# A change to a kernel

A Trainium2 kernel in Tile for eight cores. Each change is traced through the code before it is run; then its result is given, and at the end why.

## The inputs

From the reference program:

~~~python
D_MODEL = 1024
BATCH = 1
SEQ = 512
DEPTH = 2
D_SSD = D_MODEL
SSD_HEADDIM = 64
SSD_HEADS = D_SSD // SSD_HEADDIM
SSD_GROUPS = 4
SSD_HPG = SSD_HEADS // SSD_GROUPS
D_STATE = 128
SSD_CONV = 4
CHUNK = 128
D_FOX = D_MODEL
FOX_HEADDIM = 64
FOX_HEADS = D_FOX // FOX_HEADDIM
Q_BLOCK = 128
D_MIX = D_SSD + D_FOX
EVEN_SIZES = (D_MIX, D_SSD + 2 * SSD_GROUPS * D_STATE, SSD_HEADS, D_FOX, D_FOX, D_FOX, FOX_HEADS)
EVEN_IN = D_MIX + D_SSD + 2 * SSD_GROUPS * D_STATE + SSD_HEADS + 3 * D_FOX + FOX_HEADS
D_CONV = 2 * D_MODEL
CONV_WIDTH = 31
ODD_IN = 3 * D_CONV
N_EVEN = (DEPTH + 1) // 2
N_ODD = DEPTH // 2
EPS = 1e-6
kernel_name = "hybrid_ssd_fox_conformer_trunk"
_drawn_inputs = setup_float32
def setup_float32(seed: int = 0) -> dict:
    key = jax.random.key(0)
    ks = jax.random.split(key, 20)
    f32 = jnp.float32
    def nrm(k, shape, scale):
        return jax.random.normal(k, shape, f32) * scale
    def gain(k, shape):
        return 1.0 + 0.02 * jax.random.normal(k, shape, f32)
    ne, no = N_EVEN, N_ODD
    x = jax.random.normal(ks[0], (BATCH, SEQ, D_MODEL), f32)
    dt0 = jnp.exp(jax.random.uniform(ks[5], (ne, SSD_HEADS), f32, minval=math.log(1e-3), maxval=math.log(1e-1)))
    e_dt_bias = dt0 + jnp.log(-jnp.expm1(-dt0))
    e_a_log = jnp.log(jax.random.uniform(ks[6], (ne, SSD_HEADS), f32, minval=1.0, maxval=16.0))
    return {
        "x": x,
        "e_norm_pre": gain(ks[1], (ne, D_MODEL)),
        "e_w_in": nrm(ks[2], (ne, D_MODEL, EVEN_IN), D_MODEL ** -0.5),
        "e_conv_w": nrm(ks[3], (ne, SSD_CONV, D_SSD + 2 * SSD_GROUPS * D_STATE), SSD_CONV ** -0.5),
        "e_conv_b": nrm(ks[4], (ne, D_SSD + 2 * SSD_GROUPS * D_STATE), 0.02),
        "e_dt_bias": e_dt_bias,
        "e_a_log": e_a_log,
        "e_d_skip": 1.0 + 0.1 * jax.random.normal(ks[7], (ne, SSD_HEADS), f32),
        "e_fgate_b": jax.random.uniform(ks[8], (ne, FOX_HEADS), f32, minval=1.0, maxval=6.0),
        "e_ssd_norm": gain(ks[9], (ne, D_SSD)),
        "e_w_out": nrm(ks[10], (ne, D_MIX, D_MODEL), D_MIX ** -0.5),
        "e_norm_post": gain(ks[11], (ne, D_MODEL)),
        "o_norm_pre": gain(ks[12], (no, D_MODEL)),
        "o_w_in": nrm(ks[13], (no, D_MODEL, ODD_IN), D_MODEL ** -0.5),
        "o_conv_w": nrm(ks[14], (no, CONV_WIDTH, D_CONV), CONV_WIDTH ** -0.5),
        "o_conv_b": nrm(ks[15], (no, D_CONV), 0.02),
        "o_ln_g": gain(ks[16], (no, D_CONV)),
        "o_ln_b": nrm(ks[17], (no, D_CONV), 0.02),
        "o_w_out": nrm(ks[18], (no, D_CONV, D_MODEL), D_CONV ** -0.5),
        "o_norm_post": gain(ks[19], (no, D_MODEL)),
    }
def setup_float32(seed=0):
    import zlib
    import numpy as np
    out = dict(_drawn_inputs(seed))
    spreads = {}
    factors = {'e_ssd_norm': 3.458,
     'e_norm_post': 3.323,
     'o_norm_pre': 3.273,
     'o_ln_g': 14.768,
     'o_ln_b': 14.382,
     'o_norm_post': 17.001,
     'o_conv_b': 6.22}
    for name, (base, spread) in spreads.items():
        noise = np.random.default_rng([zlib.crc32(name.encode()), seed]).standard_normal(out[name].shape)
        drawn = base * np.exp(spread * noise) if base else spread * noise
        out[name] = __import__('jax').numpy.asarray(drawn.astype(out[name].dtype))
    for name, factor in factors.items():
        out[name] = (out[name] * factor).astype(out[name].dtype)
    return out
def setup_inputs():
    return {k: jnp.asarray(v).astype(jnp.bfloat16) for k, v in setup_float32(0).items()}
~~~

## The kernel

This version passes the check below. Parts that the changes do not touch are left out, as marked.

~~~python
import numpy as np
import ml_dtypes
from concourse import mybir
import concourse.bass as bass
from concourse.replica_groups import get_cc_xor_peer_info
BF = mybir.dt.bfloat16
F32 = mybir.dt.float32
ACT = mybir.ActivationFunctionType
ALU = mybir.AluOpType
AX = mybir.AxisListType
MESH = ("core_a", "core_b", "hbm")
NEG = -1e30
EPS = 1e-6
def input_shard_spec():
    return {
        "e_dt_bias": (None, MESH),
        "e_a_log": (None, MESH),
        "e_d_skip": (None, MESH),
        "e_fgate_b": (None, MESH),
        "o_conv_w": (None, None, MESH),
        "o_conv_b": (None, MESH),
    }
def _const_table():
    p = np.arange(128)[:, None]
    f = np.arange(128)[None, :]
    ident = (p == f) * 1.0
    tri = (p <= f) * 1.0
    mask_e = np.where(p > f, NEG, 0.0)
    mask_s = np.where(f > p, NEG, 0.0)
    anti = (p + np.arange(40)[None, :] == 33) * 1.0
    delta = (p % 32 == np.arange(32)[None, :]) * 1.0
    sel = np.zeros((128, 128))
    sel[64:66, 0] = 1.0
    sel[66:68, 1] = 1.0
    return np.concatenate([ident, tri, sel, np.ones((128, 128)), mask_e, mask_s, anti, delta], axis=1).astype(ml_dtypes.bfloat16)
def kernel(tc, ins, outs):
    nc = tc.nc
    V, S, T, P, SP = nc.vector, nc.scalar, nc.tensor, nc.gpsimd, nc.sync
    G = [list(range(8))]
    out = outs[0]
    ctab = nc.inline_tensor(_const_table(), name="ctab")
    pairm = nc.inline_tensor(((np.arange(128)[:, None] % 64 == np.arange(128)[None, :] % 64) / 1024.0).astype(np.float32), name="pairm")
    with tc.sbuf_pool(name="sb", bufs=1) as sb, tc.psum_pool(name="ps", bufs=7) as pp, tc.psum_pool(name="pw", bufs=1) as pw, tc.manual_schedule():
        def st(shape, dt=BF, name=None, tag=None):
            return sb.tile(shape, dt, name=name) if tag is None else sb.tile(shape, dt, name=name, tag=tag)
        def ps(dt=F32, n=512, parts=128):
            return pp.tile([parts, n], dt, tag="bank", name="bank")
# ... lines 48 to 57 left out
        warm = pw.tile([128, 512], F32, tag="w", name="warm")
        def fill(n, w_=None):
            for _ in range(n):
                T.matmul((w_ or warm)[:], lhsT=wz[:, 0:128], rhs=wz[:], start=True, stop=True)
        fill(7)
        idt = st([128, 128], name="idt")
        S.dma_start(out=idt[:], in_=ctab[:, 0:128])
        vecs = st([8, 128], name="vecs")
        P.dma_start(out=vecs[:], in_=ins["e_norm_pre"][0].rearrange("(r c) -> r c", c=128))
        xt = [st([128, 1024], name=f"xt{i}", tag=f"xt{i}") for i in range(4)]
        for i in range(4):
            (SP, SP, S, S)[i].dma_start(out=xt[i][:], in_=ins["x"][0, i * 128:(i + 1) * 128, :])
        pid = nc.sync.partition_id()
        grp = pid // 2
        ident = idt[:]
        cst = st([128, 712], name="cst")
        tri = cst[:, 0:128]
        sel = cst[64:68, 128:130]
        ones = cst[:, 256:384]
        mask_e = cst[:, 384:512]
        mask_s = cst[:, 512:640]
        anti = cst[:, 640:680]
        delta = cst[:, 680:712]
        w1f = st([128, 8224], name="w1", tag="big")
        w1 = w1f[:, 0:8224].rearrange("p (k e) -> p k e", k=8)
        wi = ins["e_w_in"][0].rearrange("(k p) e -> p k e", p=128)
        C_Q, C_K, C_ZF, C_ZS, C_X, C_BC, C_V = [i * 128 for i in (0, 1, 2, 3, 4, 5, 7)]
        def ldw(dst, src):
            SP.dma_start(out=w1[:, :, dst:dst + 128], in_=wi[:, :, bass.ds(src, 128)])
        ldw(C_Q, pid * 128 + 4112)
        ldw(C_BC, grp * 128 + (pid % 2) * 512 + 3072)
        cw = ins["e_conv_w"][0]
        cb = ins["e_conv_b"]
        vecc = st([10, 128], name="vecc")
        for j, off in enumerate((pid * 128, grp * 128 + (pid % 2) * 512 + 1024)):
            SP.dma_start(out=vecc[4 * j:4 * j + 4, :], in_=cw[:, bass.ds(off, 128)])
            SP.dma_start(out=vecc[8 + j:9 + j, :], in_=cb[:, bass.ds(off, 128)])
        ldw(C_V, pid * 128 + 6160)
        with nc.allow_non_contiguous_dma(reason="two gate columns per core"):
            SP.dma_start(out=w1[:, :, 1024:1026], in_=wi[:, :, bass.ds(pid * 2 + 4096, 2)])
            SP.dma_start(out=w1[:, :, 1026:1028], in_=wi[:, :, bass.ds(pid * 2 + 7184, 2)])
        ldw(C_K, pid * 128 + 5136)
        SP.dma_start(out=cst[:], in_=ctab[:, 128:840])
        cw2 = st([31, 256], name="cw2")
        SP.dma_start(out=cw2[:], in_=ins["o_conv_w"][0])
        ldw(C_X, pid * 128 + 2048)
        ldw(C_ZF, pid * 128 + 1024)
        ldw(C_ZS, pid * 128)
        vecl = st([42, 128], name="vecl")
        SP.dma_start(out=vecl[0:8, :], in_=ins["e_norm_post"][0].rearrange("(r c) -> r c", c=128))
        SP.dma_start(out=vecl[8:16, :], in_=ins["o_norm_pre"][0].rearrange("(r c) -> r c", c=128))
        SP.dma_start(out=vecl[16:24, :], in_=ins["e_ssd_norm"][0].rearrange("(r c) -> r c", c=128))
        SP.dma_start(out=vecl[24:40, :], in_=ins["o_ln_g"][0].rearrange("(r c) -> r c", c=128))
        SP.dma_start(out=vecl[40:42, :], in_=ins["o_conv_b"][0].rearrange("(r c) -> r c", c=128))
        dsk = st([128, 1], name="dsk")
        for h in range(2):
            SP.dma_start(out=dsk[h * 64:(h + 1) * 64, :], in_=ins["e_d_skip"][0, h:h + 1].partition_broadcast(64))
        pb = st([128, 4], name="pb")
        P.dma_start(out=pb[:, 0:2], in_=ins["e_dt_bias"][0].partition_broadcast(128))
# ... lines 117 to 119 left out
        xm = st([64, 1024], name="xm")
        SP.dma_start(out=xm[:], in_=ins["x"][0, bass.ds(pid * 64, 64), :])
        wo1 = st([128, 16, 1024], name="wo1", tag="wo1")
        wo1s = ins["e_w_out"][0].rearrange("(t p) d -> p t d", p=128)
        SP.dma_start(out=wo1[:, 8:12, :], in_=wo1s[:, 8:12, :])
        gbr = st([1, 2048], name="gbr")
        SP.dma_start(out=gbr[:], in_=ins["o_ln_b"][0:1, :])
        gpe = st([128, 512], name="gpe")
        for h in range(2):
            SP.dma_start(out=gpe[h * 64:(h + 1) * 64, :], in_=ins["o_norm_post"][0, h * 512:(h + 1) * 512].partition_broadcast(64))
        prm = st([128, 128], F32, name="prm")
        SP.dma_start(out=prm[:], in_=pairm[:, :])
        w2 = st([128, 8, 768], name="w2")
        w2s = ins["o_w_in"][0].rearrange("(k p) e -> p k e", p=128)
        epst = st([128, 1], F32, name="epst")
        V.memset(epst[:], EPS)
        o256 = st([128, 128], name="o256")
        V.memset(o256[:], 1.0 / 256)
        o1024 = st([128, 128], name="o1024")
        V.memset(o1024[:], 1.0 / 1024)
        o2048 = st([128, 128], name="o2048")
        V.memset(o2048[:], 1.0 / 2048)
        xbc = st([128, 2, 515], name="xbc")
        V.memset(xbc[:, :, 0:3], 0.0)
        ctok = st([128, 4, 68], name="ctok")
        V.memset(ctok[:], 0.0)
        hbuf = st([128, 8, 136], name="hbuf")
        V.memset(hbuf[:, :, 0:8], 0.0)
        coef = st([128, 4], F32, name="coef")
        V.memset(coef[:, 2:4], -1.0)
        S.preload_act_table_set("natural_log_exp_and_others")
        for i in range(2):
            P.memset(xall[i][:], 0.0)
        with tc.collective(replica_groups=G, sems=14,
                           shared_outs=[t_[:] for t_ in (y8, o8, ua[0], ua[1], c8[0], c8[1], z8[0], z8[1], r2a, bct, xall[0], xall[1])]) as cc:
            pv = ps(BF, 1024)
            T.transpose(pv[:, 0:8], vecs[0:8, :], ident[0:8, 0:8])
            vT = st([128, 60], F32, name="vT")
            V.tensor_copy(vT[:, 0:8], pv[:, 0:8])
            gx = st([128, 8, 128], name="gx", tag="gx")
            V.tensor_copy(gx[:], vT[:, 0:8].unsqueeze(2).broadcast_to([128, 8, 128]))
            uT = st([128, 8, 512], name="uT", tag="u8")
            junk = st([128, 1024], name="junk")
            ss = st([128, 4], F32, name="ss")
            def xpose(t):
                pxT = ps(BF, 1024)
                for d in range(8):
                    T.transpose(pxT[:, d * 128:(d + 1) * 128], xt[t][:, d * 128:(d + 1) * 128], ident)
                V.tensor_tensor(out=uT[:, :, t * 128:(t + 1) * 128], in0=pxT[:].rearrange("p (d c) -> p d c", d=8), in1=gx[:], op=ALU.mult)
                S.activation(junk[:], xt[t][:], ACT.Square, accum_out=ss[:, t:t + 1])
            pq = None
            def qtile(t):
                for k in range(8):
                    T.matmul(pq[:, t * 128:(t + 1) * 128], lhsT=w1[:, k, C_Q:C_Q + 128], rhs=uT[:, k, t * 128:(t + 1) * 128], start=(t == 0 and k == 0), stop=(k == 7), skip_group_check=True)
            for t in range(4):
                xpose(t)
# ... lines 176 to 180 left out
            pv2 = ps(BF, 1024)
            T.transpose(pv2[:, 0:10], vecc[:, :], ident[0:10, 0:10])
            V.tensor_copy(vT[:, 50:60], pv2[:, 0:10])
            vH = st([128, 10], F32, name="vH")
            V.tensor_scalar(out=vH[:], in0=vT[:, 50:60], scalar1=0.5, scalar2=None, op0=ALU.mult)
            dgx = st([128, 5, 128], name="dgx")
            P.tensor_scalar(out=dgx[:, 4, :], in0=ident, scalar1=vT[:, 58:59], scalar2=32.0, op0=ALU.mult, op1=ALU.mult)
            for k in range(4):
                P.tensor_scalar(out=dgx[:, k, :], in0=ident, scalar1=vH[:, k:k + 1], scalar2=None, op0=ALU.mult)
            lg = st([128, 4], F32, name="lg")
            S.activation(lg[:], ss[:], ACT.Ln, bias=epst[:], scale=1.0 / 1024)
# ... lines 192 to 196 left out
            V.tensor_copy(rsh[:], rs[:])
            V.tensor_tensor(out=rsl[:], in0=rs[:], in1=rsh[:], op=ALU.subtract)
            V.tensor_scalar(out=coef[:, 0:2], in0=coef[:, 0:2], scalar1=-1.0, scalar2=None, op0=ALU.mult)
            def projk(p_, col, ks):
                for k in ks:
                    T.matmul(p_[:], lhsT=w1[:, k, col:col + 128], rhs=uT[:, k, :], start=(k == 0), stop=(k == 7))
            def proj(col):
                p_ = ps()
                projk(p_, col, range(8))
                return p_
            pBC = ps()
            projk(pBC, C_BC, range(5))
            prb = ps()
            for t in range(4):
                for i, r_ in enumerate((rsh, rsl)):
                    T.matmul(prb[:, t * 128:(t + 1) * 128], lhsT=r_[:, t:t + 1].broadcast_to([128, 128]), rhs=ident, start=(t == 0 and i == 0), stop=(i == 1), skip_group_check=True)
            projk(pBC, C_BC, range(5, 8))
            rbc = st([128, 512], F32, name="rbc", tag="gx")
            S.copy(rbc[:], prb[:])
            V.tensor_tensor(out=xbc[:, 1, 3:515], in0=pBC[:], in1=rbc[:], op=ALU.mult)
            a_ = [st([128, 512], F32, name=f"a{k}", tag=f"xt{k}") for k in range(4)]
            def tap(k):
                if k == 0:
                    S.activation(a_[0][:], xbc[:, 1, 0:512], ACT.Identity, bias=vH[:, 9:10], scale=vH[:, 4:5])
                else:
                    S.mul(a_[k][:], xbc[:, 1, k:k + 512], vH[:, 4 + k:5 + k])
# ... lines 223 to 225 left out
            qT = st([128, 512], name="qT")
            V.scalar_tensor_tensor(out=qT[:], in0=pq[:], scalar=0.125, in1=rbc[:], op0=ALU.mult, op1=ALU.mult)
            pvd = [ps() for _ in range(2)]
            vtok = st([128, 4, 128], name="vtok")
            raw = st([128, 4, 4], F32, name="raw")
            rawf = raw[:].rearrange("p t c -> p (t c)")
            def pvs(t):
                return pvd[t // 2][:, (t % 2) * 132:(t % 2) * 132 + 132]
            for t in range(4):
                for k in range(8):
                    T.matmul(pvs(t), lhsT=uT[:, k, t * 128:(t + 1) * 128], rhs=w1[:, k, C_V:C_V + 132], start=(k == 0 and t % 2 == 0), stop=(k == 7), skip_group_check=True)
            for t in range(4):
                V.scalar_tensor_tensor(out=raw[:, t, :], in0=pvs(t)[:, 128:132], scalar=rs[:, t:t + 1], in1=pb[:], op0=ALU.mult, op1=ALU.add)
            V.tensor_scalar(out=raw[:, :, 2:4], in0=raw[:, :, 2:4], scalar1=-1.0, scalar2=None, op0=ALU.mult)
            ab = st([128, 16], F32, name="ab")
            V.scalar_tensor_tensor(out=ab[:], in0=rawf, scalar=-1.0, in1=rawf, op0=ALU.mult, op1=ALU.max)
# ... lines 242 to 245 left out
            P.tensor_tensor(out=a_[0][:], in0=a_[0][:], in1=a_[2][:], op=ALU.add)
            pk = proj(C_K)
            sp = st([128, 4, 4], F32, name="sp")
            V.scalar_tensor_tensor(out=sp[:].rearrange("p t c -> p (t c)"), in0=rawf, scalar=0.0, in1=ab[:], op0=ALU.max, op1=ALU.add)
            da = st([128, 4, 4], F32, name="da")
            V.tensor_tensor(out=da[:], in0=sp[:], in1=coef[:].unsqueeze(1).broadcast_to([128, 4, 4]), op=ALU.mult)
            dah = st([128, 4, 4], name="dah")
            dal = st([128, 4, 4], name="dal")
            V.tensor_copy(dah[:], da[:])
            V.tensor_tensor(out=dal[:], in0=da[:], in1=dah[:], op=ALU.subtract)
            lsp = st([128, 4, 2], F32, name="lsp")
            V.tensor_scalar(out=lsp[:], in0=sp[:, :, 0:2], scalar1=1e-30, scalar2=None, op0=ALU.max)
            S.activation(lsp[:], lsp[:], ACT.Ln)
            for t in range(4):
# ... lines 260 to 263 left out
            pcs = pw.tile([128, 512], F32, tag="w", name="pcs")
            for i, m_ in enumerate((tri, ones)):
                for j, d_ in enumerate((dhf, dlf)):
                    T.matmul(pcs[:, 16 * i:16 + 16 * i], lhsT=m_, rhs=d_, start=(i == 0 and j == 0), stop=(j == 1), skip_group_check=True)
            cs = st([128, 2, 4, 4], F32, name="cs")
            V.tensor_copy(cs[:].rearrange("p a t c -> p (a t c)"), pcs[:, 0:32])
            nck = st([128, 4, 2], F32, name="nck")
            pre = st([128, 4, 2], F32, name="pre")
            V.tensor_copy(pre[:, 1, :], cs[:, 1, 0, 2:4])
            V.tensor_tensor(out=pre[:, 2, :], in0=pre[:, 1, :], in1=cs[:, 1, 1, 2:4], op=ALU.add)
            V.tensor_tensor(out=pre[:, 3, :], in0=pre[:, 2, :], in1=cs[:, 1, 2, 2:4], op=ALU.add)
            V.tensor_scalar(out=nck[:, 0, :], in0=cs[:, 0, 0, 2:4], scalar1=-1.0, scalar2=None, op0=ALU.mult)
            V.scalar_tensor_tensor(out=nck[:, 1:4, :], in0=cs[:, 0, 1:4, 2:4], scalar=-1.0, in1=pre[:, 1:4, :], op0=ALU.mult, op1=ALU.subtract)
            V.tensor_copy(ctok[:, :, 0:33:32], nck[:])
            V.tensor_tensor(out=ctok[:, :, 1:34:32], in0=nck[:], in1=ctok[:, :, 0:33:32], op=ALU.subtract)
            V.tensor_copy(ctok[:, :, 64:67:2], cs[:, 0, :, 0:2])
            V.tensor_tensor(out=ctok[:, :, 65:68:2], in0=cs[:, 0, :, 0:2], in1=ctok[:, :, 64:67:2], op=ALU.subtract)
            dd = st([128, 4, 2], F32, name="dd")
            V.tensor_tensor(out=dd[:], in0=cs[:, 1, :, 0:2], in1=cs[:, 0, :, 0:2], op=ALU.subtract)
            ncs = st([128, 4, 2], F32, name="ncs")
            V.tensor_tensor(out=ncs[:], in0=lsp[:], in1=cs[:, 0, :, 0:2], op=ALU.subtract)
            E, R = [], []
            pe = [None, None]
            def erow(h, n=512):
                pe[h] = ps()
                T.matmul(pe[h][:, 0:n], lhsT=sel[:, h:h + 1].broadcast_to([4, 128]), rhs=crow[64:68, 512 - n:512], start=True, stop=(n < 512), skip_group_check=True)
            def emask(h):
                T.matmul(pe[h][:].rearrange("p (t c) -> p t c", t=4), lhsT=ident, rhs=mask_e.unsqueeze(1).broadcast_to([128, 4, 128]), start=False, stop=True, skip_group_check=True)
                e_ = st([128, 512], name=f"E{h}")
                for t in range(4):
                    S.activation(e_[:, t * 128:(t + 1) * 128], pe[h][:, t * 128:(t + 1) * 128], ACT.Exp, bias=ncs[:, t, h:h + 1])
                E.append(e_)
            def rexp(h):
                erow(h, 384)
                r_ = st([128, 384], name=f"R{h}")
                S.activation(r_[:], pe[h][:, 0:384], ACT.Exp)
                R.append(r_)
            S.activation(dd[:], dd[:], ACT.Exp)
            dec = st([128, 4, 2], F32, name="dec")
            S.activation(dec[:], cs[:, 1, :, 0:2], ACT.Exp)
            pX = ps()
            projk(pX, C_X, range(8))
            pcr = ps(BF, 1024)
            for t in range(4):
                T.transpose(pcr[0:68, t * 128:(t + 1) * 128], ctok[:, t, :], ident)
            crow = st([68, 512], name="crow")
            V.tensor_copy(crow[:], pcr[0:68, 0:512])
            kT = st([128, 512], name="kT")
            V.tensor_tensor(out=kT[:], in0=pk[:], in1=rbc[:], op=ALU.mult)
            pZF = pw.tile([128, 512], F32, tag="w", name="pZF")
            projk(pZF, C_ZF, range(4))
            S.activation(a_[1][:], a_[0][:], ACT.Tanh)
            mine = st([128, 512], name="mine")
            V.scalar_tensor_tensor(out=mine[:], in0=a_[1][:], scalar=1.0, in1=a_[0][:], op0=ALU.add, op1=ALU.mult)
            for arm in tc.SwitchCoreId([mybir.EngineType.Pool], n=128):
                for x_ in range(2):
                    peer = get_cc_xor_peer_info(arm.logical, x_)
                    cc.remote_dma(bct[:, arm.logical % 2, :], mine[:], remote_sem=cc.sems[9], pid=peer.peer_pid, routing_id=peer.peer_routing_id, dma_engine_mask=peer.peer_dma_mask)
            cc.wait_inc(cc.sems[9], 32, acquire=[bct[:]])
            BT, CT = bct[:, 0, :], bct[:, 1, :]
            for i in (3, 0, 1):
# ... lines 325 to 328 left out
            emask(1)
            V.tensor_tensor(out=xbc[:, 0, 3:515], in0=pX[:], in1=rbc[:], op=ALU.mult)
            w1s = st([128, 4, 2], F32, name="w1s")
            V.tensor_tensor(out=w1s[:], in0=dd[:], in1=sp[:, :, 0:2], op=ALU.mult)
# ... lines 333 to 340 left out
            rinv = st([128, 4, 2], F32, name="rinv")
            Pq = [[None] * 2 for _ in range(4)]
            pT = [[None] * 2 for _ in range(4)]
            def s1mm(ts):
                bk = {(t, h): ps() for t in ts for h in range(2)}
                for t in ts:
                    N = (t + 1) * 128
                    for h in range(2):
                        T.matmul(bk[t, h][:, 0:N], lhsT=qT[h * 64:h * 64 + 64, t * 128:N], rhs=kT[h * 64:h * 64 + 64, 0:N], start=True, stop=False, skip_group_check=True)
                for t in ts:
                    N = (t + 1) * 128
                    for h in range(2):
                        T.matmul(bk[t, h][:, 0:N], lhsT=ones[h * 32:h * 32 + 2, :], rhs=crow[h * 32:h * 32 + 2, 0:N], start=False, stop=False, skip_group_check=True)
                for t in ts:
                    N = (t + 1) * 128
                    for h in range(2):
                        T.matmul(bk[t, h][:, N - 128:N], lhsT=ident, rhs=mask_s, start=False, stop=True, skip_group_check=True)
                return bk
            def s1soft(ts, bk):
                for t in ts:
                    N = (t + 1) * 128
                    for h in range(2):
                        V.tensor_reduce(out=nmx[:, t, h:h + 1], in_=bk[t, h][:, 0:N], axis=AX.X, op=ALU.max, negate=True)
                        Pq[t][h] = st([128, N], name=f"P{t}{h}")
                        S.activation(Pq[t][h][:], bk[t, h][:, 0:N], ACT.Exp, bias=nmx[:, t, h:h + 1], accum_out=rsum[:, t, h:h + 1])
            def s1(ts):
                s1soft(ts, s1mm(ts))
            def pnorm(t):
                V.reciprocal(rinv[:, t, :], rsum[:, t, :])
                for h in range(2):
                    V.tensor_scalar(out=Pq[t][h][:], in0=Pq[t][h][:], scalar1=rinv[:, t, h:h + 1], scalar2=None, op0=ALU.mult)
            def ptr(t, eng):
                n = (t + 1) * 128
                p_ = ps(BF, 1024)
                for h in range(2):
                    for j in range(t + 1):
                        T.transpose(p_[:, h * n + j * 128:h * n + (j + 1) * 128], Pq[t][h][:, j * 128:(j + 1) * 128], ident)
                b_ = st([128, 2 * n], name=f"pT{t}")
                for h in range(2):
                    pT[t][h] = b_[:, h * n:(h + 1) * n]
                if eng is V:
                    V.tensor_copy(b_[:], p_[:, 0:2 * n])
                else:
                    S.copy(b_[:], p_[:, 0:2 * n])
            s1((3,))
            bk2 = s1mm((2,))
            pcX = ps()
            T.matmul(pcX[:], lhsT=dgx[:, 4, :], rhs=wz[:], start=True, stop=False)
            for k in range(4):
                T.matmul(pcX[:], lhsT=dgx[:, k, :], rhs=xbc[:, 0, k:k + 512], start=False, stop=(k == 3))
            S.activation(a_[2][:], pcX[:], ACT.Tanh)
            s1soft((2,), bk2)
            pnorm(3)
            s1((1, 0))
            xs = st([128, 512], name="xs")
            xsT = xs[:]
            V.scalar_tensor_tensor(out=xsT, in0=a_[2][:], scalar=1.0, in1=pcX[:], op0=ALU.add, op1=ALU.mult)
            pnorm(2)
            projk(pZF, C_ZF, range(4, 8))
            ptr(3, S)
            dgk = st([128, 128], name="dgk")
            P.tensor_scalar(out=dgk[:], in0=ident, scalar1=dsk[:], scalar2=None, op0=ALU.mult)
            ptk = ps(BF, 1024)
            for t in range(4):
                T.transpose(ptk[:, t * 128:(t + 1) * 128], xsT[:, t * 128:(t + 1) * 128], ident)
            for t in range(3):
                T.transpose(ptk[:, 512 + t * 128:512 + (t + 1) * 128], BT[:, t * 128:(t + 1) * 128], ident)
            xd = st([128, 4, 2, 64], name="xd")
            xdd = st([128, 6, 2, 64], name="xdd")
            V.tensor_copy(xd[:].rearrange("p t h c -> p (t h c)"), ptk[:, 0:512])
            btok = st([128, 3, 128], name="btok")
            S.copy(btok[:].rearrange("p t c -> p (t c)"), ptk[:, 512:896])
            for t, a0, n in ((0, 0, 3), (1, 3, 2), (2, 5, 1)):
                P.tensor_tensor(out=xdd[:, a0:a0 + n], in0=xd[:, t].unsqueeze(1).broadcast_to([128, n, 2, 64]), in1=w6[:, a0:a0 + n, :].unsqueeze(3).broadcast_to([128, n, 2, 64]), op=ALU.mult)
            pnorm(1)
            pnorm(0)
            pcb = ps()
            for t in range(4):
                sl = slice(t * 128, (t + 1) * 128)
                T.matmul(pcb[:, sl], lhsT=BT[:, sl], rhs=CT[:, sl], start=(t == 0), stop=True, skip_group_check=True)
            ptr(2, V)
            rexp(0)
# ... lines 423 to 428 left out
            zft = junk[:, 0:512]
            V.tensor_tensor(out=zft, in0=pZF[:], in1=rbc[:], op=ALU.mult)
            cbs = st([128, 512], name="cbs")
            S.copy(cbs[:], pcb[:])
# ... lines 433 to 439 left out
            for h in range(2):
                g_ = st([128, 512], name=f"G{h}")
                V.tensor_tensor(out=g_[:], in0=cbs[:], in1=E[h][:], op=ALU.mult)
                Gm.append(g_)
            pst = ps()
            for o, ix in enumerate(((0,), (1, 3), (2, 4, 5))):
                for n, i in enumerate(ix):
                    T.matmul(pst[:, o * 128:(o + 1) * 128], lhsT=btok[:, n, :], rhs=xdd[:, i].rearrange("p h c -> p (h c)"), start=(o == 0), stop=(n == len(ix) - 1), skip_group_check=True)
            Hs = st([128, 3, 128], name="Hs")
            H = [Hs[:, i, :] for i in range(3)]
            S.copy(Hs[:].rearrange("p i c -> p (i c)"), pst[:, 0:384])
            projk(pZS, C_ZS, range(4, 8))
            pav = ps()
            for t in (3, 2, 1, 0):
                for j in range(t + 1):
                    for h in range(2):
                        T.matmul(pav[h * 64:(h + 1) * 64, t * 128:(t + 1) * 128], lhsT=vtok[:, j, h * 64:(h + 1) * 64], rhs=pT[t][h][:, j * 128:(j + 1) * 128], start=(t == 3 and j == 0), stop=(j == t), skip_group_check=True)
            zst = junk[:, 512:1024]
            V.tensor_tensor(out=zst, in0=pZS[:], in1=rbc[:], op=ALU.mult)
            szs = st([128, 512], name="szs")
            S.activation(szs[:], zst, ACT.Silu)
            oT = st([128, 512], name="oT")
            V.tensor_tensor(out=oT[:], in0=pav[:], in1=szf[:], op=ALU.mult)
            inc = cc.remote_dma_broadcast_einops(o8[:], oT[:].rearrange("p (s f) -> p s f", s=8), remote_sem=cc.sems[0], rearrange="R P S F -> S P R F")
            cc.wait_inc(cc.sems[0], inc, acquire=[o8[:]])
            warm = pw.tile([128, 512], F32, tag="w", name="warm3")
            S.preload_act_table_set("abs_reciprocal_sqrt_and_small")
            yT = st([128, 512], name="yT")
            for u in range(2):
                py = ps()
                us = slice(u * 256, (u + 1) * 256)
                T.matmul(py[:, 0:256], lhsT=dgk[:], rhs=xsT[:, us], start=True, stop=False, skip_group_check=True)
                for t in (2 * u, 2 * u + 1):
                    for h in range(2):
                        T.matmul(py[h * 64:(h + 1) * 64, (t % 2) * 128:(t % 2 + 1) * 128], lhsT=xd[:, t, h, :], rhs=Gm[h][:, t * 128:(t + 1) * 128], start=False, stop=(t == 0), skip_group_check=True)
                for t in (2 * u, 2 * u + 1):
                    for h in range(2):
                        if t:
                            T.matmul(py[h * 64:(h + 1) * 64, (t % 2) * 128:(t % 2 + 1) * 128], lhsT=H[t - 1][:, h * 64:(h + 1) * 64], rhs=Ch[h][:, (t - 1) * 128:t * 128], start=False, stop=True, skip_group_check=True)
                V.tensor_tensor(out=yT[:, us], in0=py[:, 0:256], in1=szs[:, us], op=ALU.mult)
            inc = cc.remote_dma_broadcast_einops(y8[:], yT[:].rearrange("p (s f) -> p s f", s=8), remote_sem=cc.sems[1], rearrange="R P S F -> S P R F")
            cc.wait_inc(cc.sems[1], inc, acquire=[y8[:]])
            pcw = ps()
            for g in range(8):
                for q in range(4):
                    T.matmul(pcw[q * 32:(q + 1) * 32, g * 34:(g + 1) * 34], lhsT=cw2[:, g * 32:(g + 1) * 32], rhs=anti[0:31, 3 - q:37 - q], start=(g == 0), stop=True, skip_group_check=True)
            wt = st([128, 272], name="wt")
            V.tensor_scalar(out=wt[:], in0=pcw[:, 0:272], scalar1=0.5, scalar2=None, op0=ALU.mult)
            D = st([128, 8, 34, 32], name="D")
            def build_d(g):
                P.tensor_tensor(out=D[:, g], in0=wt[:, g * 34:(g + 1) * 34].unsqueeze(2).broadcast_to([128, 34, 32]), in1=delta.unsqueeze(1).broadcast_to([128, 34, 32]), op=ALU.mult)
            for g in range(8):
                build_d(g)
            V.tensor_copy(w2[0:1, 0, 256:258], o8[0:1, 0, 0:2])
            for i, off in ((1, 2048), (0, 0), (2, 4096)):
                SP.dma_start(out=w2[:, :, i * 256:(i + 1) * 256], in_=w2s[:, :, bass.ds(pid * 256 + off, 256)])
            pxm = ps(BF, 1024)
            for d in range(8):
                T.transpose(pxm[:, d * 64:(d + 1) * 64], xm[:, d * 128:(d + 1) * 128], ident[0:64, 0:64])
            xmT = st([128, 8, 64], name="xmT")
            pvl = ps(BF, 1024)
            T.transpose(pvl[:, 0:42], vecl[:, :], ident[0:42, 0:42])
            V.tensor_copy(vT[:, 8:50], pvl[:, 0:42])
            def b64(ap, n):
                return ap.unsqueeze(1).broadcast_to([128, n, 64])
            wo2s = ins["o_w_out"][0].rearrange("(t p) d -> p t d", p=128)
            sq = st([128, 8, 64], name="sq", tag="sq")
# ... lines 507 to 509 left out
            yw = st([128, 8, 64], name="yw")
            V.tensor_tensor(out=yw[:], in0=y8[:], in1=vT[:, 24:32].unsqueeze(2).broadcast_to([128, 8, 64]), op=ALU.mult)
            po = [ps() for _ in range(2)]
            def out1(half, ds):
                src, base = ((o8, 8), (yn, 0))[half]
                for d, r in ([(d, r) for d in ds for r in range(8)] if half == 0 else [(d, r) for q in range(2) for d in ds for r in range(4 * q, 4 * q + 4)]):
                    if True:
                        T.matmul(po[d // 4][:, (d % 4) * 64:(d % 4 + 1) * 64], lhsT=wo1[:, base + r, d * 128:(d + 1) * 128], rhs=src[:, r, :], start=(half == 0 and d % 4 == 0 and r == 0), stop=(half == 1 and r == 7), skip_group_check=True)
            yn = st([128, 8, 64], name="yn")
            out1(0, range(4))
# ... lines 520 to 526 left out
            for q in range(2):
                V.tensor_tensor(out=yn[:, 4 * q:4 * q + 4, :].rearrange("p (g u) t -> p g u t", u=2), in0=yw[:, 4 * q:4 * q + 4, :].rearrange("p (g u) t -> p g u t", u=2), in1=rg[:, 2 * q:2 * q + 2, :].unsqueeze(2).broadcast_to([128, 2, 2, 64]), op=ALU.mult)
            V.tensor_copy(xmT[:].rearrange("p a b -> p (a b)"), pxm[:, 0:512])
            xmg = st([128, 8, 64], name="xmg")
            V.tensor_tensor(out=xmg[:], in0=xmT[:], in1=vT[:, 16:24].unsqueeze(2).broadcast_to([128, 8, 64]), op=ALU.mult)
            sq1 = st([128, 8, 64], name="sq1", tag="sq")
            og = st([128, 8, 64], name="og")
            ogg = st([128, 8, 64], name="ogg")
            p1 = ps()
            for i in range(2):
                dd_ = slice(4 * i, 4 * i + 4)
                out1(1, range(4 * i, 4 * i + 4))
                S.activation(sq1[:, dd_, :].rearrange("p d t -> p (d t)"), po[i][:, 0:256], ACT.Square)
                for o_, g_ in ((ogg, g12[:, 4 * i:4 * i + 4]), (og, vT[:, 8 + 4 * i:12 + 4 * i])):
                    V.tensor_tensor(out=o_[:, dd_, :], in0=po[i][:, 0:256].rearrange("p (d t) -> p d t", d=4), in1=g_.unsqueeze(2).broadcast_to([128, 4, 64]), op=ALU.mult)
            fill(1)
            def stats64(src3, ntile, onesm, p_=None, name="r_"):
                p_ = p_ or ps()
                for d in range(ntile):
                    T.matmul(p_[:, 0:64], lhsT=onesm[:], rhs=src3[:, d, :], start=(d == 0), stop=(d == ntile - 1))
                r_ = st([128, 64], name=name)
                S.activation(r_[:], p_[:, 0:64], ACT.Abs_reciprocal_sqrt, bias=epst[:])
                return r_
            r1 = stats64(sq1, 8, o1024, p1)
            fill(4)
            wo2t = st([128, 16, 1024], name="wo2t", tag="wo1")
            def wo2(t):
                return wo2t[:, t, :]
            ug = st([128, 8, 64], name="ug")
            uv = [slice(0, 2), slice(2, 8)]
            for i, v in enumerate(uv):
                V.tensor_tensor(out=ug[:, v, :], in0=ogg[:, v, :], in1=b64(r1[:], (2, 6)[i]), op=ALU.mult)
# ... lines 559 to 569 left out
            def uak(k):
                return ua[0][:, :, k, :] if k < 2 else ua[1][:, :, k - 2, :]
            def pgv(bk, c, base, i):
                for k in (range(2), range(2, 8))[i]:
                    T.matmul(bk[c][:].rearrange("p (r t) -> p r t", r=8), lhsT=w2[:, k, base + c * 128:base + (c + 1) * 128], rhs=uak(k), start=(k == 0), stop=(k == 7))
            pgv(bg, 0, 256, 0)
            r2 = stats64(sq2, 8, o1024, name="r2")
# ... lines 577 to 584 left out
            for b, n in ((0, 6), (6, 5), (11, 5)):
                SP.dma_start(out=wo2t[:, b:b + n, :], in_=wo2s[:, b:b + n, :])
            px1 = ps(BF, 1024)
            for d in range(8):
                h = d // 4
                T.transpose(px1[h * 64:(h + 1) * 64, (d % 4) * 128:(d % 4 + 1) * 128], x1[:, d, :], ident)
            x1t = st([128, 512], name="x1t")
            V.tensor_copy(x1t[:], px1[:, 0:512])
# ... lines 593 to 604 left out
            def phases(c):
                p_ = ps()
                for g in range(4):
                    for q in range(4):
                        T.matmul(p_[q * 32:(q + 1) * 32, g * 128:(g + 1) * 128], lhsT=ident[:, g * 32:(g + 1) * 32], rhs=hh[:, c, q:512:4], start=(g == 0), stop=True, skip_group_check=True)
                return p_
            ph0 = phases(0)
            V.tensor_copy(hbuf[:, 0:4, 8:136], ph0[:].rearrange("p (g j) -> p g j", g=4))
            zs = [st([128, 8, 64], name=f"zs{c}", tag=f"zs{c}") for c in range(2)]
            def zmm(p_, c, ks):
                for k in ks:
                    T.matmul(p_[:].rearrange("p (r t) -> p r t", r=8), lhsT=w2[:, k, 512 + c * 128:512 + (c + 1) * 128], rhs=uak(k), start=(k == 0), stop=(k == 7))
            def zsend(c):
                inc = cc.remote_dma_broadcast_einops(z8[c][:], zs[c][:], remote_sem=cc.sems[(4, 13)[c]], rearrange="R P S F -> S P R F")
                cc.wait_inc(cc.sems[(4, 13)[c]], inc, acquire=[z8[c][:]])
# ... lines 620 to 647 left out
            def squares(c):
                V.tensor_tensor(out=sqc[c][:, 0:4, :], in0=c8[c][:, 0:4, :], in1=c8[c][:, 0:4, :], op=ALU.mult)
                if c:
                    S.activation(sqc[c][:, 4:8, :], c8[c][:, 4:8, :], ACT.Square)
                else:
                    V.tensor_tensor(out=sqc[c][:, 4:8, :], in0=c8[c][:, 4:8, :], in1=c8[c][:, 4:8, :], op=ALU.mult)
            def lnstat(c):
                for p_, src in ((psm, c8[c]), (pst2, sqc[c])):
                    for t in range(8):
                        T.matmul(p_[:, 0:64], lhsT=o2048[:], rhs=src[:, t, :], start=(c == 0 and t == 0), stop=(c == 1 and t == 7), skip_group_check=True)
# ... lines 658 to 687 left out
            def gate(q):
                c, b = q // 2, 4 * (q % 2)
                for r in range(4):
                    T.matmul(ph[q][:, r * 64:(r + 1) * 64], lhsT=dgg[:, 2 * (b + r) + c, :], rhs=cr[c][:, b + r, :], start=False, stop=True, skip_group_check=True)
                S.activation(hf[c][:, b:b + 4, :].rearrange("p t c -> p (t c)"), ph[q][:, 0:256], ACT.Silu)
                if c:
                    S.activation(zg[:, b:b + 4, :], zg[:, b:b + 4, :], ACT.Silu)
                V.tensor_tensor(out=hf[c][:, b:b + 4, :], in0=hf[c][:, b:b + 4, :], in1=(zg if c else z8[0])[:, b:b + 4, :], op=ALU.mult)
# ... lines 696 to 698 left out
            def out2(pf, i, c, rs):
                for r in rs:
                    for h in range(2):
                        T.matmul(pf[h * 64:(h + 1) * 64, 0:256], lhsT=hf[c][:, r, :], rhs=wo2(2 * r + c)[:, h * 512 + i * 256:h * 512 + (i + 1) * 256], start=(c == 0 and r == 0), stop=(c == 1 and r == 7), skip_group_check=True)
# ... lines 703 to 742 left out
~~~

## The check

Each version is built for the chip and then run in the instruction-level simulator with its race detector on. The run must end, and the outputs must be finite and agree with the reference within bounds. A version can fail by a data race, a semaphore race, a deadlock, NaN or inf, wrong values, a read of memory that it has not written, or a refusal by the build. The simulator fills memory that was never written with NaN and refuses most reads of bytes that still belong to an earlier tile. Tile gives a tile its slot at its first write; tiles of one tag take their slots in the order in which the code first writes them, while other ready work may be reordered; a deadlock over slots is found when the kernel is built. The race detector takes semaphore waits and drains, with what follows from them, as order. Queue order serves between TensorE's matmuls and transposes, except in the row-tile case below; on another engine it does not order a compute instruction's write after an earlier compute instruction's read, whatever the distance. It also counts as data races, when nothing orders them, two engines on one PSUM bank and 32-partition quadrant, reads included; two matmuls from different row tiles of one tiling mode into one bank and quadrant; and two Pool instructions in which different Q7 cores both read or both write the same 16 partitions, the cores being counted from each operand's start partition. A wait on an engine's compute instruction covers its earlier compute instructions. Most reads of SBUF or PSUM bytes last written under another tensor's name are refused, padding included.

## Change 1, to the kernel above

~~~diff
--- before.py
+++ after.py
@@ -30,8 +30,9 @@
     anti = (p + np.arange(40)[None, :] == 33) * 1.0
     delta = (p % 32 == np.arange(32)[None, :]) * 1.0
     sel = np.zeros((128, 128))
-    sel[64:66, 0] = 1.0
-    sel[66:68, 1] = 1.0
+    sel[2:4, 0] = 1.0
+    sel[4:6, 1] = 1.0
+    sel[[0, 1, 64, 65], 2] = 1.0
     return np.concatenate([ident, tri, sel, np.ones((128, 128)), mask_e, mask_s, anti, delta], axis=1).astype(ml_dtypes.bfloat16)
 def kernel(tc, ins, outs):
     nc = tc.nc
@@ -72,7 +73,7 @@
         ident = idt[:]
         cst = st([128, 712], name="cst")
         tri = cst[:, 0:128]
-        sel = cst[64:68, 128:130]
+        sel = cst[:, 128:131]
         ones = cst[:, 256:384]
         mask_e = cst[:, 384:512]
         mask_s = cst[:, 512:640]
@@ -141,7 +142,7 @@
         V.memset(o2048[:], 1.0 / 2048)
         xbc = st([128, 2, 515], name="xbc")
         V.memset(xbc[:, :, 0:3], 0.0)
-        ctok = st([128, 4, 68], name="ctok")
+        ctok = st([128, 4, 128], name="ctok")
         V.memset(ctok[:], 0.0)
         hbuf = st([128, 8, 136], name="hbuf")
         V.memset(hbuf[:, :, 0:8], 0.0)
@@ -274,19 +275,21 @@
             V.tensor_tensor(out=pre[:, 3, :], in0=pre[:, 2, :], in1=cs[:, 1, 2, 2:4], op=ALU.add)
             V.tensor_scalar(out=nck[:, 0, :], in0=cs[:, 0, 0, 2:4], scalar1=-1.0, scalar2=None, op0=ALU.mult)
             V.scalar_tensor_tensor(out=nck[:, 1:4, :], in0=cs[:, 0, 1:4, 2:4], scalar=-1.0, in1=pre[:, 1:4, :], op0=ALU.mult, op1=ALU.subtract)
-            V.tensor_copy(ctok[:, :, 0:33:32], nck[:])
-            V.tensor_tensor(out=ctok[:, :, 1:34:32], in0=nck[:], in1=ctok[:, :, 0:33:32], op=ALU.subtract)
-            V.tensor_copy(ctok[:, :, 64:67:2], cs[:, 0, :, 0:2])
-            V.tensor_tensor(out=ctok[:, :, 65:68:2], in0=cs[:, 0, :, 0:2], in1=ctok[:, :, 64:67:2], op=ALU.subtract)
+            V.tensor_copy(ctok[:, :, 0:65:64], nck[:])
+            V.tensor_tensor(out=ctok[:, :, 1:66:64], in0=nck[:], in1=ctok[:, :, 0:65:64], op=ALU.subtract)
+            V.tensor_copy(ctok[:, :, 2:5:2], cs[:, 0, :, 0:2])
+            V.tensor_tensor(out=ctok[:, :, 3:6:2], in0=cs[:, 0, :, 0:2], in1=ctok[:, :, 2:5:2], op=ALU.subtract)
             dd = st([128, 4, 2], F32, name="dd")
             V.tensor_tensor(out=dd[:], in0=cs[:, 1, :, 0:2], in1=cs[:, 0, :, 0:2], op=ALU.subtract)
             ncs = st([128, 4, 2], F32, name="ncs")
             V.tensor_tensor(out=ncs[:], in0=lsp[:], in1=cs[:, 0, :, 0:2], op=ALU.subtract)
+            kT = st([128, 512], name="kT")
+            V.tensor_tensor(out=kT[:], in0=pk[:], in1=rbc[:], op=ALU.mult)
             E, R = [], []
             pe = [None, None]
             def erow(h, n=512):
                 pe[h] = ps()
-                T.matmul(pe[h][:, 0:n], lhsT=sel[:, h:h + 1].broadcast_to([4, 128]), rhs=crow[64:68, 512 - n:512], start=True, stop=(n < 512), skip_group_check=True)
+                T.matmul(pe[h][:, 0:n], lhsT=sel[:, h:h + 1].broadcast_to([128, 128]), rhs=crow[:, 512 - n:512], start=True, stop=(n < 512), skip_group_check=True)
             def emask(h):
                 T.matmul(pe[h][:].rearrange("p (t c) -> p t c", t=4), lhsT=ident, rhs=mask_e.unsqueeze(1).broadcast_to([128, 4, 128]), start=False, stop=True, skip_group_check=True)
                 e_ = st([128, 512], name=f"E{h}")
@@ -305,11 +308,9 @@
             projk(pX, C_X, range(8))
             pcr = ps(BF, 1024)
             for t in range(4):
-                T.transpose(pcr[0:68, t * 128:(t + 1) * 128], ctok[:, t, :], ident)
-            crow = st([68, 512], name="crow")
-            V.tensor_copy(crow[:], pcr[0:68, 0:512])
-            kT = st([128, 512], name="kT")
-            V.tensor_tensor(out=kT[:], in0=pk[:], in1=rbc[:], op=ALU.mult)
+                T.transpose(pcr[:, t * 128:(t + 1) * 128], ctok[:, t, :], ident)
+            crow = st([128, 512], name="crow")
+            V.tensor_copy(crow[:], pcr[:, 0:512])
             pZF = pw.tile([128, 512], F32, tag="w", name="pZF")
             projk(pZF, C_ZF, range(4))
             S.activation(a_[1][:], a_[0][:], ACT.Tanh)
@@ -350,11 +351,13 @@
                 for t in ts:
                     N = (t + 1) * 128
                     for h in range(2):
-                        T.matmul(bk[t, h][:, 0:N], lhsT=ones[h * 32:h * 32 + 2, :], rhs=crow[h * 32:h * 32 + 2, 0:N], start=False, stop=False, skip_group_check=True)
+                        T.matmul(bk[t, h][:, 0:N], lhsT=sel[h * 64:h * 64 + 64, 2:3].broadcast_to([64, 128]), rhs=crow[h * 64:h * 64 + 64, 0:N], start=False, stop=False, skip_group_check=True)
                 for t in ts:
                     N = (t + 1) * 128
-                    for h in range(2):
-                        T.matmul(bk[t, h][:, N - 128:N], lhsT=ident, rhs=mask_s, start=False, stop=True, skip_group_check=True)
+                    for u in range(2):
+                        for h in range(2):
+                            rr = slice((h + u) % 2 * 64, (h + u) % 2 * 64 + 64)
+                            T.matmul(bk[t, h][:, N - 128:N], lhsT=ident[rr, :], rhs=mask_s[rr, :], start=False, stop=(u == 1), skip_group_check=True)
                 return bk
             def s1soft(ts, bk):
                 for t in ts:
@@ -391,10 +394,11 @@
             S.activation(a_[2][:], pcX[:], ACT.Tanh)
             s1soft((2,), bk2)
             pnorm(3)
-            s1((1, 0))
+            bk10 = s1mm((1, 0))
             xs = st([128, 512], name="xs")
             xsT = xs[:]
             V.scalar_tensor_tensor(out=xsT, in0=a_[2][:], scalar=1.0, in1=pcX[:], op0=ALU.add, op1=ALU.mult)
+            s1soft((1, 0), bk10)
             pnorm(2)
             projk(pZF, C_ZF, range(4, 8))
             ptr(3, S)
@@ -449,6 +453,9 @@
             H = [Hs[:, i, :] for i in range(3)]
             S.copy(Hs[:].rearrange("p i c -> p (i c)"), pst[:, 0:384])
             projk(pZS, C_ZS, range(4, 8))
+            pys = [ps() for _ in range(2)]
+            for u in range(2):
+                T.matmul(pys[u][:, 0:256], lhsT=dgk[:], rhs=xsT[:, u * 256:(u + 1) * 256], start=True, stop=False, skip_group_check=True)
             pav = ps()
             for t in (3, 2, 1, 0):
                 for j in range(t + 1):
@@ -466,9 +473,8 @@
             S.preload_act_table_set("abs_reciprocal_sqrt_and_small")
             yT = st([128, 512], name="yT")
             for u in range(2):
-                py = ps()
+                py = pys[u]
                 us = slice(u * 256, (u + 1) * 256)
-                T.matmul(py[:, 0:256], lhsT=dgk[:], rhs=xsT[:, us], start=True, stop=False, skip_group_check=True)
                 for t in (2 * u, 2 * u + 1):
                     for h in range(2):
                         T.matmul(py[h * 64:(h + 1) * 64, (t % 2) * 128:(t % 2 + 1) * 128], lhsT=xd[:, t, h, :], rhs=Gm[h][:, t * 128:(t + 1) * 128], start=False, stop=(t == 0), skip_group_check=True)
~~~

### Trace

**Step 1. The diff, hunk by hunk.**
- Constant table: `sel` becomes rows 2:4 in column 0, rows 4:6 in column 1, and rows 0, 1, 64, 65 in column 2.
- `sel = cst[:, 128:131]`: all 128 partitions, three columns.
- `ctok` grows from [128, 4, 68] to [128, 4, 128].
- `ctok` column writes move to 0/64, 1/65, 2/4 and 3/5; `kT` is computed earlier; `erow` contracts over 128 rows.
- `pcr` transposes fill 128 partitions; `crow` is [128, 512]; the old `kT` lines go.
- `s1mm`: the bias matmul goes from K=2 to K=64; the mask matmul goes from one K=128 to two K=64 halves, in an order set by `u` and `h`.
- `s1((1, 0))` splits into `s1mm` and `s1soft`, with the `xs` computation between.
- Two `pys` banks (tag `bank`, bufs 7) are written before `pav`, and the loop uses `pys[u]`.

**Step 2. Does the new `sel` select the right rows?** `cst` is loaded from `ctab[:, 128:840]`, so `cst[:, 0:128]` is tri and columns 128:256 are the `sel` block. `cst[:, 128:131]` is therefore its columns 0 to 2. The row order of `crow` is the column order of `ctok`. `ctok[:, :, 2:5:2]` takes columns 2 and 4, the high parts for heads 0 and 1. `3:6:2` takes columns 3 and 5, the low parts. Column 0 of `sel` sums rows 2 and 3 (head 0), and column 1 sums rows 4 and 5 (head 1). These match.

**Step 3. Column 2.** `0:65:64` gives columns 0 and 64, `1:66:64` gives 1 and 65. For h=0, `sel[0:64, 2:3]` has ones at 0 and 1; for h=1, `sel[64:128, 2:3]` has ones at 64 and 65. Rows 2 to 5 of `crow` are nonzero but meet zeros in column 2. The sums equal the old K=2 sums.

**Step 4. Is the rest of `crow` written?** The zero weights would not hide a NaN. `V.memset(ctok[:], 0.0)` covers all 128 columns, the four transposes write all of `pcr[:, 0:512]`, and `V.tensor_copy(crow[:], pcr[:, 0:512])` writes all 128 partitions. Every operand is finite. `ctok` adds 60 × 4 × 2 = 480 bytes per partition, while `crow` keeps 1024. Growth is small.

**Step 5. `kT` moved earlier.** It reads `pk`, written by `pk = proj(C_K)` above, and `rbc`, written by `S.copy(rbc[:], prb[:])`. Both precede the new place. `kT` has its own tag, and freeing `pk` sooner only eases the banks.

**Step 6. `erow`.** The stationary is a [128, 128] broadcast of one column, the moving operand is `crow[:, 512 - n:512]`, and both start at partition 0. The following `emask` matmul has `lhsT=ident`, also 128 rows. Both use the whole array, so queue order serves.

**Step 7. The mask halves: is the value right?** For u=0, h=0: `rr` = 0:64. For u=0, h=1: 64:128. For u=1, h=0: (0+1)%2 = 1, so 64:128. For u=1, h=1: 0:64. Each bank receives both halves, and ident rows 0:64 against `mask_s` rows 0:64 fill output partitions 0 to 63 and add zero elsewhere. The two halves together give the full mask. `stop` stands on u=1. The arithmetic agrees.

**Step 8. The mask halves: which row tiles write which bank?** Run `s1mm((3,))`, N = 512. Call the banks A = `bk[3, 0]` and B = `bk[3, 1]`.
- `qT`/`kT`: rows 0:64 into A[0:512], rows 64:128 into B[0:512].
- Bias: rows 0:64 into A, rows 64:128 into B.
- u=0: rows 0:64 into A[384:512], rows 64:128 into B[384:512].
- u=1: rows 64:128 into A[384:512], rows 0:64 into B[384:512].

Every one has K=64 and 128 output columns, so all eight run in one tiling mode with row tiles at 0 and 64. Up to u=0 a bank sees one row tile only. At u=1, bank A is written from row tile 64 after its writes from row tile 0, on all four quadrants and the same 128 columns. B is the mirror.

**Step 9. Does anything order those two writes?** Between the u=0 write of A and the u=1 write of A stands one matmul, row tile 64 into B. It shares a row tile with the later write, so it orders that tile's own queue, but it says nothing of row tile 0. No read by another engine and no semaphore stands between. The check takes queue order between TensorE's matmuls and transposes except across row tiles of one tiling mode writing one bank and quadrant. The Trainium skill's PSUM page says that different row tiles cannot access one bank at the same time, that software must synchronise them, and that such writes measured on the chip raised the collision error or gave wrong sums. The tensor engine page does record matmuls starting and ending in program order, but it also shows tiles of distinct row groups running concurrently a few ns apart, so that record does not keep their writes to one bank apart.

The semaphores that Tile generates do not help: two TensorE instructions on one bank get queue order only. The bank is one tile, `ps()` per (t, h), so both writes fall in it.

**Step 10. Was this present before?** Formerly A saw K=64 rows at 0, then K=2 rows at 0, then K=128. For h=1 it saw 64:128, then 32:34, then the full array. No two of them were different row tiles of the same mode. The conflict is new, and it recurs in `s1mm((2,))` and `s1mm((1, 0))`: for t=0, N−128 = 0, so the halves overlap the whole written range.

**Step 11. The `bk10` split.** `bk10` takes four banks while `pcX` holds one. `s1soft((2,), bk2)` stands before `s1mm((1, 0))`, so bk2 frees without depending on bk10. The `xs` operation on Vector needs only `a_[2]` and `pcX`. No cycle shows. Both `s1soft` reads come after `bk10` is written.

**Step 12. `pys`.** `dgk` is written by Pool and `xsT` by Vector well above. Each `pys[u]` opens with `start=True` in its own bank, and later accumulation has `start=False` with K=128, so the row tile is the full array. The two banks stay held across `pav`, whose read into `oT` needs neither. `pst` is released by the `Hs` copy above. Some slots in between are in lines left out, but in the printed ones no wait goes back to a later `pys` release.

**Step 13. Weighing.** The selection, the zeros, the values and the bank slots hold in the printed lines. The fault found is the u=1 mask matmul, which enters a bank from the other 64-row tile with nothing ordering it behind the first tile's writes. It is met in the first call, `s1((3,))`, on any schedule, since TensorE issues these matmuls in this order. Forecast: the race detector reports a PSUM data race between the mask halves.

Verdict before the run: it fails with a data race (chance of passing: 8 in 100).

### Result

The version failed with a data race.

~~~text
concourse.bass_interp.WorkerRaceCondition: Worker process crashed during simulation: 1 (exit code 1), 2 (exit code 1), 3 (exit code 1), 4 (exit code 1), 5 (exit code 1), 6 (exit code 1), 7 (exit code 1), 8 (exit code 1)
Worker 1 raised bass_rust.PsumBankConflict: PSUM bank conflict (core 0): PE WRITE(bank_759) and the earlier PE WRITE(bank_759) both use PSUM bank 5, partitions 0-31, and nothing orders them: the earlier instruction is PE instruction #316 and engine PE is only synchronized with PE instructions through #290. PSUM collision: two Tensor Engine matmuls from different row tiles (stationary operands at SBUF partitions 0 and 64, tiling mode 64x128) write the same PSUM bank quadrant (partitions 0-127 and 0-127) without ordering. The PE array runs different row tiles of one tiling mode concurrently; on  [cut]
Prior Instruction I-765 :  PE Matmult out=[dt.float32@bank_759_set+384:[[512, 128], [1, 128]]] in=[dt.bfloat16@cst_141_set+512:[[712, 64], [1, 128]], dt.bfloat16@idt_127_set:[[128, 64], [1, 128]]] start_tensor_calc=False stop_tensor_calc=False tile_size=(64, 128) tile_position=(0, 0) ldweights=False  layer=timed_kernel
Current Instruction I-767 :  PE Matmult out=[dt.float32@bank_759_set+384:[[512, 128], [1, 128]]] in=[dt.bfloat16@cst_141_set+46080:[[712, 64], [1, 128]], dt.bfloat16@idt_127_set+8192:[[128, 64], [1, 128]]] start_tensor_calc=False stop_tensor_calc=True tile_size=(64, 128) tile_position=(64, 0) ldweights=False  update:S[PE_88]+=6 layer=timed_kernel
Prior Instruction Traceback:
File "kernel.py", line 388, in kernel
s1((3,))
File "kernel.py", line 370, in s1
s1soft(ts, s1mm(ts))
File "kernel.py", line 360, in s1mm
T.matmul(bk[t, h][:, N - 128:N], lhsT=ident[rr, :], rhs=mask_s[rr, :], start=False, stop=(u == 1), skip_group_check=True)
~~~

## Trying a fix

Steps 8 and 9 found this. I-765 is u=0, h=0 (rows at partition 0, tile position (0, 0)); I-767 is u=1, h=0 (partition 64). Both write columns 384:512 of bank_759. One 128-row matmul per bank supplies both mask halves without a row-tile switch.

~~~diff
--- before.py
+++ after.py
@@ -355,8 +355,6 @@
                 for t in ts:
                     N = (t + 1) * 128
-                    for u in range(2):
-                        for h in range(2):
-                            rr = slice((h + u) % 2 * 64, (h + u) % 2 * 64 + 64)
-                            T.matmul(bk[t, h][:, N - 128:N], lhsT=ident[rr, :], rhs=mask_s[rr, :], start=False, stop=(u == 1), skip_group_check=True)
+                    for h in range(2):
+                        T.matmul(bk[t, h][:, N - 128:N], lhsT=ident, rhs=mask_s, start=False, stop=True, skip_group_check=True)
                 return bk
             def s1soft(ts, bk):
~~~

Each score bank then sees one 64-row tile, followed by a full-array matmul in another tiling mode, the kind of sequence the passing kernel had. All three s1mm calls are covered. Bank allocation and tile sizes stay as in the version that already built. The remaining risk is a second fault hidden behind this early one, in the moved bk10 or pys work; nothing printed shows one. Chance of passing: 90 in 100.

The patched version passed the check.

The pass confirms, in the simulator, that the full-row mask matmul cures the race in all three `s1mm` calls; the patched version was not run on a chip. It adds no wait. It gives up the K=64 split of the mask, and with it any overlap of the two heads' mask halves in separate row tiles. The bias change, the wider `ctok` and `crow`, the early `kT`, the `bk10` split and `pys` remain, but no run tested any of them alone.

## Why change 1 failed

The deciding rule is in the message and on the Trainium skill's PSUM page: two matmuls from different row tiles of one tiling mode may not write one bank and quadrant unless something orders them, and queue order does not. Before change 1, one K=128 matmul over `ident` and `mask_s` used the whole array, so no second 64-row tile entered a bank. A chip is exposed too: the page measured error 1004 for such writes at four or more columns, and these have 128.

The trace in hindsight. Steps 8 and 9 decided it, and the message confirms the pair that they name, in `s1((3,))`. The recounts hold: 480 bytes of growth in `ctok`, eight matmuls in the call, four banks for `bk10`. The patched version keeps the `sel` columns, `ctok`, `crow`, early `kT`, `bk10` split and `pys`, so its pass bears out steps 2 to 6, 11 and 12 for the simulator. Step 12 rested partly on left-out lines, as it said. Step 7's arithmetic holds when recounted, but the patched version no longer runs those halves.

To carry over. When a full-row matmul into a PSUM bank is split into K=64 halves, list the stationary start partition of every matmul that writes that bank. Two different row tiles of one tiling mode that write one quadrant of it with no ordering between them are a data race, however far apart they stand in the queue.
